# A change to a kernel

A Trainium2 kernel in raw Bass for eight cores. Each change is traced through the code before it is run; then its result is given, and at the end why.

## The inputs

From the reference program:

~~~python
D_MODEL = 2048
BATCH = 1
SEQ = 8192
DEPTH = 1
DEC_BATCH = 32
DEC_SEQ = 4
PAST_LEN = 16384
D_MIX = D_MODEL
D_ATTN = D_MIX // 2
D_CHUNK = D_MIX - D_ATTN
HEAD_DIM = 64
N_HEADS_A = D_ATTN // HEAD_DIM
CHUNK = 128
GROUP_WIDTH_B = 128
N_GROUPS_B = D_CHUNK // GROUP_WIDTH_B
DILATIONS = ((128, 1), (512, 4), (2048, 16))
MAX_WINDOW = 2048
BLOCK = 128
ROPE_THETA = 10000.0
EPS = 1e-6
NEG_INF = -1e30
SPLITS = (D_ATTN, 2 * D_ATTN, 3 * D_ATTN, 4 * D_ATTN, 4 * D_ATTN + D_CHUNK, 4 * D_ATTN + 2 * D_CHUNK)
D_IN = 4 * D_ATTN + 3 * D_CHUNK
def setup_inputs(seed: int = 0) -> dict:
    key = jax.random.key(seed)
    ks = jax.random.split(key, 14)
    wb = min(MAX_WINDOW, PAST_LEN)
    nrm = jax.random.normal
    f32 = jnp.float32
    return {
        'x_prompt': nrm(ks[0], (BATCH, SEQ, D_MODEL), f32),
        'x_sample': nrm(ks[1], (DEC_BATCH, DEC_SEQ, D_MODEL), f32),
        'cache_k': nrm(ks[2], (DEPTH, DEC_BATCH, wb, N_HEADS_A, HEAD_DIM), f32),
        'cache_v': nrm(ks[3], (DEPTH, DEC_BATCH, wb, N_HEADS_A, HEAD_DIM), f32),
        'norm_g': 1.0 + 0.02 * nrm(ks[4], (DEPTH, D_MODEL), f32),
        'w_in': nrm(ks[5], (DEPTH, D_MODEL, D_IN), f32) * D_MODEL ** -0.5,
        'ln_g': 1.0 + 0.02 * nrm(ks[6], (DEPTH, D_CHUNK), f32),
        'ln_b': 0.02 * nrm(ks[7], (DEPTH, D_CHUNK), f32),
        'w_s': nrm(ks[8], (DEPTH, N_GROUPS_B, CHUNK, CHUNK), f32) * CHUNK ** -0.5,
        'b_s': 1.0 + 0.02 * nrm(ks[9], (DEPTH, N_GROUPS_B, CHUNK), f32),
        'w_out': nrm(ks[10], (DEPTH, D_MIX, D_MODEL), f32) * D_MIX ** -0.5,
        'final_g': 1.0 + 0.02 * nrm(ks[11], (D_MODEL,), f32),
    }
~~~

## The kernel

This version passes the check below. Parts that the changes do not touch are left out, as marked.

~~~python
import numpy as np
from contextlib import ExitStack
import concourse.bass as bass
import concourse.mybir as mybir
from concourse.bass_utils import run_bass_kernel_spmd
F32, BF16 = mybir.dt.float32, mybir.dt.bfloat16
AF = mybir.ActivationFunctionType
ALU = mybir.AluOpType
AX = mybir.AxisListType
NCORES = 8
D = 2048
DIN = 7168
TOWN = 1024
THALO = 2048
EPS = 1e-6
SCALE = 0.125
C_Q, C_K, C_V, C_GA, C_U, C_VC, C_GB = 0, 1024, 2048, 3072, 4096, 5120, 6144
def sl(start, n, step):
    return slice(start, start + (n - 1) * step + 1, step)
class Arena:
    def __init__(self, ap, nwords):
        self.ap = ap
        self.n = nwords
        self.p = 0
    def f32(self, n):
        self.p = (self.p + 15) // 16 * 16
        a = self.ap[:, self.p:self.p + n]
        self.p += n
        assert self.p <= self.n, ("arena overflow", self.p, self.n)
        return a
    def bf(self, n):
        assert n % 2 == 0
        return self.f32(n // 2).bitcast(BF16)
def blk_rows(n):
    if n < 24:
        return 128, (n % 8) * 128
    return 16, 1024
PIECES = [C_K, C_K + 512, C_V, C_V + 512, C_VC, C_VC + 512, C_U, C_U + 512, C_Q, C_Q + 512]
SLOT = [1, 2, 0, 3, 1, 2, 0, 1, 2, 0]
SLOT_USE = [SLOT[:p].count(SLOT[p]) for p in range(10)]
PREV_PIECE = [max([q for q in range(p) if SLOT[q] == SLOT[p]], default=None) for p in range(10)]
CBLK = [24] + list(range(16, 24))
TSPLIT = ((0, 352), (352, 344), (696, 344))
def tile_list():
    def nat(n, p):
        return (p, n, blk_rows(n)[1], blk_rows(n)[0])
# ... lines 47 to 56 left out
TILES = tile_list()
NT = len(TILES)
LAST_OF_P = [max(k for k, t in enumerate(TILES) if t[0] == p) for p in range(10)]
FIRST_OF_P = [min(k for k, t in enumerate(TILES) if t[0] == p) for p in range(10)]
ROPES = [k for k, t in enumerate(TILES) if t[0] in (0, 1, 8, 9)]
ROPE_OF = {k: r for r, k in enumerate(ROPES)}
NKR = sum(1 for k in ROPES if TILES[k][0] < 2)
KVT = [k for k, t in enumerate(TILES) if t[0] < 4]
VSCR = [k for k in KVT if TILES[k][0] >= 2 and TILES[k][1] < 24]
VSCR_OF = {k: i for i, k in enumerate(VSCR)}
OWN = [k for k in KVT if TILES[k][1] >= 16]
OWN_OF = {k: i for i, k in enumerate(OWN)}
OWNK = [k for k in OWN if TILES[k][0] < 2]
OWNV = [k for k in OWN if TILES[k][0] >= 2]
LAST_READ = {n: max(k for k in KVT if TILES[k][1] == n) for n in range(25)}
LAST_ROPE_OF_BLK = {n: max(ROPE_OF[k] for k in KVT if TILES[k][1] == n and TILES[k][0] < 2) for n in range(25)}
MULS = [k for k, t in enumerate(TILES) if t[0] in (6, 7)]
MUL_OF = {k: q for q, k in enumerate(MULS)}
FIRST_MID = next(k for k, t in enumerate(TILES) if t[1] == 8)
GCOLS = [('b', 0), ('b', 1)]
# ... lines 77 to 79 left out
GTILES = [(kind, c, t0, nt) for (kind, c) in GCOLS for (t0, nt) in TSPLIT]
NG = len(GTILES)
GPIECES = [(kind, 2 * q) for q in range(4) for kind in ('b', 'a')]
GPIECE_LAST = [max(g for g, t in enumerate(GTILES) if t[0] == kind and t[1] in (c, c + 1)) for (kind, c) in GPIECES]
def order_p():
    ev = [('W', 0), ('W', 1)]
    st = dict(x=0, s=0, t=0, fr=0)
    def build(n):
        while st['x'] <= min(n + 2, 24):
            ev.append(('X', st['x']))
            st['x'] += 1
            if st['x'] <= 2:
                ev.append(('S', st['s']))
                st['s'] += 1
        while st['s'] <= min(n + 1, 24):
            ev.append(('S', st['s']))
            st['s'] += 1
        ev.append(('T', n))
        st['t'] = n + 1
    roped = []
    muls = []
    for k, (p, b, t0, nt) in enumerate(TILES):
# ... lines 102 to 112 left out
        ev.append(('N', k))
        if roped and k - roped[0] >= 2:
            ev.append(('F', ROPE_OF[roped.pop(0)]))
        ev.append(('E', k))
        if k in ROPE_OF:
            roped.append(k)
        for q in range(4, 10):
            if k == LAST_OF_P[PREV_PIECE[q]] + 1:
                ev.append(('W', q))
        if FIRST_MID <= k and (k - FIRST_MID) % 9 == 0 and (k - FIRST_MID) // 9 < 8:
            ev.append(('PC', (k - FIRST_MID) // 9))
        if k == LAST_OF_P[7] + 4:
            ev.append(('PG', 0))
        if k == LAST_OF_P[8] + 1:
            ev.append(('PG', 1))
        if k == NT - 1:
            ev.append(('PG', 2))
        if k == LAST_OF_P[3]:
            while roped:
                ev.append(('F', ROPE_OF[roped.pop(0)]))
            ev.append(('CI', 0))
        if p in (4, 5):
            pos = CBLK.index(b)
            if p == 4 and pos >= 1:
                ev.append(('R', pos - 1))
# ... lines 138 to 151 left out
        if k == FIRST_OF_P[7]:
            ev.append(('TQ', 0))
    while roped:
        ev.append(('F', ROPE_OF[roped.pop(0)]))
    return ev
ORDERP = order_p()
def order_a():
    chunks = [(g, j) for g in range(NG - 3) for j in range(16)]
    ev, gpos, late, made = [], 0, [], 0
    ns, np_, su = 0, 0, []
    for u in range(160):
        h, i = u // 20, u % 20
        if h < 7 and i == 10:
            ev.append(('QZ', h + 1))
        ev.append(('QK', u))
        if ns < 32 and u >= 4 + 4.65 * ns and ns - np_ < 2:
            ev.append(('SQ', ns))
            su.append(u)
            ns += 1
        if made < len(late) and late[made][0] <= u:
            ev.append(('GY', late[made][1]))
            made += 1
        n = len(chunks) * (u + 1) // 160
        while gpos < n:
            g, j = chunks[gpos]
            m = min(n - gpos, 16 - j)
            ev.append(('G', g, j, j + m))
            gpos += m
            if j + m == 16:
                ev.append(('GE', g))
                late.append((u + 1, g))
        if u >= 2:
            ev.append(('PV', u - 2))
        if np_ < ns and u >= su[np_] + 2 and 2 <= gpos % 16 <= 11:
            ev.append(('SP', np_, gpos // 16))
            np_ += 1
            if np_ % 2 == 0 and np_ // 2 + 1 < 16:
                ev.append(('CL', np_ // 2 + 1))
            if np_ == 32:
                ev.append(('WO', 8))
        if h >= 1 and i == 1:
            ev.append(('XC', h - 1))
        if h >= 1 and i in (2, 3, 4):
            ev.append(('FIN', h - 1, i - 2))
        if late and made and u >= late[0][0] + (3 if GTILES[late[0][1]][0] == 'a' else 0):
            ev.append(('GM', late.pop(0)[1]))
            made -= 1
        if h >= 1 and i == 4:
            ev.append(('WO', h - 1))
        if gpos >= 16 * (GPIECE_LAST[5] + 1) and ('WO', 9) not in ev:
            ev.append(('WO', 9))
    ev += [('PV', 158), ('PV', 159), ('XC', 7)]
    ev += [('GY', g) for _, g in late[made:]]
    ev += [('GM', g) for _, g in late]
    for g in range(NG - 3, NG):
        ev += [('G', g, 0, 16), ('GE', g), ('GY', g)]
        if g == NG - 3:
            ev += [('FIN', 7, part) for part in range(3)]
    ev += [('GM', g) for g in range(NG - 3, NG)]
    assert np_ == 32, np_
    order = [e[0] + str(e[1]) for e in ev if e[0] in ('GE', 'GY', 'GM')]
    assert all(order.index('GY%d' % g) < order.index('GE%d' % (g + 1)) for g in range(NG - 1))
    assert all(order.index('GM%d' % g) < order.index('GY%d' % (g + 3)) for g in range(NG - 3))
    return ev
ORDERA = order_a()
SLOTS = [(e[0], e[1]) for e in ORDERA if e[0] in ('QK', 'SQ')]
SLOT_OF = {e: n for n, e in enumerate(SLOTS)}
SP_TILE = {e[1]: e[2] for e in ORDERA if e[0] == 'SP'}
SP_BEFORE = {g: max([it for it in SP_TILE if SP_TILE[it] < g], default=None) for g in range(NG)}
def build_program():
    nc = bass.Bass("TRN2", target_bir_lowering=False)
    def din(name, shape, dt=F32):
        return nc.dram_tensor(name, list(shape), dt, kind="ExternalInput").ap()
    def dout(name, shape, dt=F32):
        return nc.dram_tensor(name, list(shape), dt, kind="ExternalOutput").ap()
# ... lines 227 to 252 left out
    kscr = nc.dram_tensor("kscr", [4, 1024, 1024], BF16, kind="Internal").ap()
    vscr = nc.dram_tensor("vscr", [3072, 8 * 192], BF16, kind="Internal").ap()
    w_in_v = w_in.rearrange("(j p) c -> p j c", p=128)
    w_out_v = w_out.rearrange("(j p) c -> p j c", p=128)
    NW = 53200
    with ExitStack() as es:
        arena_t = es.enter_context(nc.sbuf_tensor("arena", [128, NW], F32))
        ps = es.enter_context(nc.psum_tensor("ps", [128, 4096], F32))
        psb = ps[:, :].bitcast(BF16)
        def sem(name):
            return es.enter_context(nc.semaphore(name))
        def sems(name, n):
            return [sem("%s%d" % (name, i)) for i in range(n)]
        A = Arena(arena_t, NW)
# ... lines 267 to 271 left out
        KT = A.bf(8 * 3072).rearrange("p (h t) -> p h t", h=8)
# ... lines 273 to 275 left out
        QTA = A.bf(8 * 1040).rearrange("p (h t) -> p h t", h=8)
        CT = A.bf(8 * 1040).rearrange("p (h t) -> p h t", h=8)
# ... lines 278 to 288 left out
        A.p = aq_mark
# ... lines 290 to 294 left out
        A.p = aq_mark
# ... lines 296 to 299 left out
        A.p = s3_mark
# ... lines 301 to 309 left out
        A.p = s3_mark
# ... lines 311 to 316 left out
        A.p = wm_mark
# ... lines 318 to 324 left out
        os_ = [A.f32(16) for _ in range(2)]
        assert A.p <= ln_mark
        A.p = ln_mark
        Vt = A.bf(37 * 192).rearrange("p (m c) -> p m c", m=37)
        KTsP = A.bf(8 * 128).rearrange("p (h t) -> p h t", h=8)
        A.p = s3_mark
        PTf = [A.bf(512) for _ in range(3)]
        QZ = [A.bf(2 * 1024).rearrange("p (e t) -> p e t", e=2) for _ in range(2)]
        rD = A.f32(1024)
        gx = A.f32(352)
        gc = A.f32(352)
        gy = [A.bf(352) for _ in range(3)]
        assert A.p <= wm_mark
        wg_marks = [r_mark + 4096, r_mark + 6144, r_mark + 8192]
        WG = []
        for a in wg_marks:
            A.p = a
            WG.append(A.bf(16 * 256).rearrange("p (j c) -> p j c", j=16))
        KTq, Vc, WoK = [], [], []
        for a in (r_mark + 10240, r_mark + 2048):
# ... lines 345 to 349 left out
        A.p = wg_marks[2]
        WoG = [A.bf(2048), A.bf(2048)]
        A.p = r_mark
        XYc = [A.f32(1024) for _ in range(2)]
        A.p = xnT_mark
# ... lines 355 to 357 left out
        A.p = ln_mark
        fgb = A.f32(2048)
        def wo_rows(j):
            if 8 <= j < 15:
                return [KT[:, j - 8, 0:1024], KT[:, j - 8, 1024:2048]]
            if j == 15 or j < 2:
                a = {15: 0, 0: 2, 1: 4}[j]
                return [KT[:, a, 2048:3072], KT[:, a + 1, 2048:3072]]
            r = WoK[j - 2] if j < 6 else WoG[j - 6]
            return [r[:, 0:1024], r[:, 1024:2048]]
        XY = ps[:, 0:2048].rearrange("p (e t) -> p e t", e=2)
# ... lines 369 to 416 left out
        s_qzc = sem("qz_copied")
        s_g = sem("gate_full")
        s_gex = sem("gate_exp_step")
        s_gf = sem("gate_bank_free")
        s_gm = sem("gate_mul_done")
        s_wg = sems("wg_in", 3)
        s_sgs = sem("gate_samp_done")
        s_sgm = sem("gate_samp_mul_done")
        s_xc = sem("acc_x_copied")
        s_yc = sem("acc_y_copied")
        s_gx = sem("gate_copied")
        s_qk = sem("qk_done")
        s_exp = sem("exp_done")
        s_pt = sem("pt_done")
        s_pv = sem("pv_done")
        s_ln = sem("ln_done")
        s_rd = sem("rd_done")
        s_fm = sem("fin_mul_done")
        s_kc = sems("kc_in", 2)
        s_vc = sems("vc_in", 2)
# ... lines 437 to 454 left out
        def x_src(n):
            if n < 16:
                return x_halo[n * 128:(n + 1) * 128, :]
            return x_own[(n - 16) * 128:(n - 15) * 128, :] if n < 24 else x_samp[:, :]
        def own_src(b):
            return x_own[b * 128:(b + 1) * 128, :] if b < 8 else x_samp[:, :]
        def own_rows(b):
            return 128 if b < 8 else 16
        def nbank(k):
            return ps[:, (4 + k % 2) * 512:(5 + k % 2) * 512]
        def pst_of(n):
            return psb[:, (n % 2) * 2048:(n % 2 + 1) * 2048].rearrange("p (j t) -> p j t", j=16)
        def pk_of(r):
            s = r % 2
            return psb[:, (6 + s) * 1024:(6 + s) * 1024 + 512].rearrange("p (i t) -> p i t", i=4)
        def rope_bufs(r):
            s = r % 2
            return (raw[s], rt[s], rtmp[s], rob[s]) if r < NKR else (rawq[s], rtq[s], rtmpq[s], robq[s])
        def rope_tab(k):
            p, n, t0, nt = TILES[k]
            return tabs[n % 8] if p < 2 else tabq[:, n - 16, :]
        def rope_dst(k):
            p, n, t0, nt = TILES[k]
            h4 = 4 * (p % 2)
            if p >= 8:
                return QTA[:, h4:h4 + 4, t0:t0 + nt]
            if n == 24:
                return KTs[:, h4:h4 + 4, 0:16]
            lt = n * 128 if n < 16 else 2048 + t0
            return KT[:, h4:h4 + 4, lt:lt + 128]
        def mix_ps(pos):
            return ps[:, (pos % 2) * 1024:(pos % 2) * 1024 + 8 * own_rows((pos - 1) % 9)].rearrange("p (g t) -> p g t", g=8)
        def ps_slot(n):
            return ps[:, (4 + n % 2) * 512:(5 + n % 2) * 512]
        def ps_unit(u):
            return ps_slot(SLOT_OF['QK', u])
        def ps_sample(it):
            return ps_slot(SLOT_OF['SQ', it])[:, 0:72].rearrange("p (m q) -> p m q", m=9)
        def gbank(g):
            return ps[:, (6 + g % 2) * 512:(6 + g % 2) * 512 + GTILES[g][3]]
        def sample_out(it):
            c = (6 + (SP_TILE[it] + 1) % 2) * 512
            return ps[:, c:c + 8], ps[:, c + 8:c + 16]
        def gpiece(g):
            kind, c, t0, nt = GTILES[g]
            return GPIECES.index((kind, c // 2 * 2)), 128 * (c % 2)
# ... lines 501 to 527 left out
        def unit_mask(u):
            i = u % 20
            return mtab[:, 0 if i < 4 else 1 if i == 4 else 2 if i < 12 else 3 if i < 16 else 4, :]
        def tensor_program(E):
            E.wait_ge(s_const, 32)
            for ev in ORDERP:
# ... lines 534 to 544 left out
                elif ev[0] == 'N':
# ... lines 546 to 553 left out
                    W = Wst[SLOT[p]]
# ... lines 555 to 591 left out
            for ev in ORDERA:
# ... lines 593 to 605 left out
                elif ev[0] == 'PV':
# ... lines 607 to 618 left out
                    for e in range(2):
                        for n, (vt, pc, oc) in enumerate(unit_values(u, e)):
                            ins = E.matmul(out=XY[:, e, oc], lhsT=Vt[:, vt, 64 * e:64 * e + 128], rhs=PTf[u % 3][:, pc], start=(u % 20 == 0 and n < 2), stop=False, skip_group_check=True)
                    ins.then_inc(s_pv, 1)
                elif ev[0] == 'G':
                    g, j0, j1 = ev[1], ev[2], ev[3]
                    kind, c, t0, nt = GTILES[g]
                    w, cs = gpiece(g)
                    if j0 == 0:
                        E.wait_ge(s_wg[w % 3], 16 * (w // 3 + 1))
                        if g >= 2:
                            E.wait_ge(s_gx, g - 1)
                        if SP_BEFORE[g] is not None:
                            E.wait_ge(s_sos, SP_BEFORE[g] + 1)
                    for j in range(j0, j1):
                        ins = E.matmul(out=gbank(g), lhsT=WG[w % 3][:, j, cs:cs + 128], rhs=xnT[:, j, t0:t0 + nt], start=(j == 0), stop=(j == 15))
                    if j1 == 16:
                        ins.then_inc(s_g, 1)
                elif ev[0] == 'SQ':
                    it = ev[1]
                    b, hp = it // 2 % 4, it // 8 * 2 + it % 2
# ... lines 640 to 647 left out
                elif ev[0] == 'SP':
                    it, g = ev[1], ev[2]
                    hp = it // 8 * 2 + it % 2
                    qi, sub, s = it // 2, it % 2, it % 2
                    pN, pD = sample_out(it)
                    E.wait_ge(s_sm, it + 1)
                    E.wait_ge(s_vc[qi % 2], 32 * (qi // 2 + 1))
                    if it >= 1:
                        E.wait_ge(s_sos, it)
                    if g >= 1:
                        E.wait_ge(s_gx, g)
                    for m in range(8):
                        E.matmul(out=pN, lhsT=Vc[qi % 2][:, m, 128 * sub:128 * sub + 128], rhs=PTs[s][:, m, :], start=(m == 0), stop=False)
                    E.matmul(out=pN, lhsT=Vs[0:16, hp * 128:hp * 128 + 128], rhs=PTs[s][0:16, 8, :], start=False, stop=True)
                    E.wait_ge(s_ssum, it + 1)
                    E.matmul(out=pD, lhsT=onesf, rhs=PTsum[s][:, 0:8], start=True, stop=True).then_inc(s_spv, 1)
            for b in range(9):
                nt = own_rows(b)
                if b == 0:
                    E.wait_ge(s_xc, 8)
                    E.wait_ge(s_yc, 8)
                if b == 1:
                    E.wait_ge(s_exp, len(SLOTS))
                    E.wait_ge(s_gx, NG)
                    E.wait_ge(s_sos, 32)
                if b >= 2:
                    E.wait_ge(s_yf, b - 1)
                po = ps[:, (b % 2) * 2048:(b % 2 + 1) * 2048]
                parts = [(q, j) for q in range(4) for j in range(8, 16)] + [(q, j) for q in range(4) for j in range(8)]
                if b >= 1:
                    parts = [(q, j % 16) for q in range(4) for j in range(8, 24)]
                for n, (q, j) in enumerate(parts):
                    if b == 0 and q == 0:
                        if j == 8:
                            E.wait_ge(s_gm, NG)
                            E.wait_ge(s_sgm, 1)
                        if j == 0:
                            E.wait_ge(s_fm, 32)
                        E.wait_ge(s_wo[j], 32 if j in (15, 0, 1) else 16)
                    lh = QTA[:, j, b * 128:b * 128 + nt] if j < 8 else CT[:, j - 8, b * 128:b * 128 + nt]
# ... lines 688 to 690 left out
        def scalar_program(E):
            for ev in ORDERP:
                if ev[0] == 'S':
# ... lines 694 to 697 left out
                    if n >= 2:
                        E.wait_ge(s_tr, n - 1)
                    E.activation(out=xn[n % 2][0:nt, :], in_=xst[n % 2][0:nt, :], func=AF.Square, accum_out=sm[0:nt, c0:c0 + 1]).then_inc(s_ssq, 1)
                    E.wait_ge(s_ms, n + 1)
                    E.activation(out=sm[0:nt, c0 + 2:c0 + 3], in_=sm[0:nt, c0 + 1:c0 + 2], func=AF.Sqrt).then_inc(s_sd, 1)
                elif ev[0] == 'T':
                    n = ev[1]
                    nt, tok0 = blk_rows(n)
                    E.wait_ge(s_tr, n + 1)
                    if 8 <= n < 24:
                        E.wait_ge(s_nat, LAST_READ[n - 8] + 1)
                    E.activation(out=xnT[:, 0:8, tok0:tok0 + nt], in_=pst_of(n)[:, 0:8, 0:nt], func=AF.Copy).then_inc(s_xa, 1)
                elif ev[0] == 'F':
                    r = ev[1]
                    nt = TILES[ROPES[r]][3]
                    E.wait_ge(s_ktr, r + 1)
                    if r == NKR:
                        E.wait_ge(s_vcn, 8)
                        E.wait_ge(s_vcs, 16)
                    E.activation(out=rope_dst(ROPES[r]), in_=pk_of(r)[:, :, 0:nt], func=AF.Copy).then_inc(s_kt, 1)
                elif ev[0] == 'E':
                    k = ev[1]
# ... lines 720 to 722 left out
                    if k in ROPE_OF:
# ... lines 724 to 727 left out
                        if r == NKR:
                            E.wait_ge(s_mix, 9)
                        E.activation(out=rope_bufs(r)[0][0:nt, :], in_=nbank(k)[0:nt, :], func=AF.Copy).then_inc(s_natf, 1)
                    elif p < 4:
                        if k in VSCR_OF:
# ... lines 733 to 735 left out
                            if v >= 2:
                                E.wait_ge(s_vs[v % 2], 16 * (v // 2))
                            E.activation(out=vbf[v % 2][:, :, 0:3:2, :], in_=nbank(k).rearrange("p (h e c) -> p h e c", h=4, e=2), func=AF.Copy).then_inc(s_vbf, 1)
                            if n < 16:
                                E.wait_ge(s_vbf, v + 1)
                        else:
                            E.activation(out=Vs[0:16, cc:cc + 512], in_=nbank(k)[0:16, :], func=AF.Copy).then_inc(s_vsd2, 1)
                        if k in OWN_OF:
                            o = OWN_OF[k]
                            if o >= 3:
                                E.wait_ge(s_of[o % 3], 16 * (o // 3))
                            E.activation(out=of[o % 3][0:nt, :], in_=nbank(k)[0:nt, :], func=AF.Copy).then_inc(s_vf, 1)
                            E.wait_ge(s_vf, OWNV.index(k) + 1)
                        E.sem_inc(s_natf, 1)
                    elif p < 6:
# ... lines 751 to 759 left out
                    else:
# ... lines 761 to 763 left out
                        if q >= 5:
                            E.wait_ge(s_tm, q - 4)
                        E.activation(out=sil[q % 5][:, 0:nt], in_=nbank(k)[:, 0:nt], func=AF.Gelu_apprx_tanh).then_inc(s_natf, 1)
                elif ev[0] == 'R':
                    pos = ev[1]
                    nt = own_rows((pos - 1) % 9)
                    c0 = 48 + 8 * (pos % 2)
                    E.wait_ge(s_vst, 4 * pos + 4)
                    E.activation(out=sm[0:nt, c0 + 6:c0 + 7], in_=sm[0:nt, c0 + 5:c0 + 6], func=AF.Sqrt).then_inc(s_vsd, 1)
                    if pos == 1:
                        E.wait_ge(s_vsf, 1)
                        E.wait_ge(s_xfree, 1)
                        E.activation(out=vcn[0:16, 8, :], in_=vco[0][0:16, :], func=AF.Copy).then_inc(s_vns, 1)
            for ev in ORDERA:
                if ev[0] == 'QK':
# ... lines 779 to 782 left out
                    if u >= 3:
                        E.wait_ge(s_pv, u - 2)
                    E.activation(out=PTf[u % 3], in_=ps_unit(u), func=AF.Exp, scale=SCALE).then_inc(s_exp, 1)
                elif ev[0] == 'XC':
                    hp = ev[1]
                    E.wait_ge(s_pv, 20 * (hp + 1))
                    if hp >= 1:
                        E.wait_ge(s_fm, 4 * hp)
                    E.activation(out=XYc[0], in_=XY[:, 0, :], func=AF.Copy).then_inc(s_xc, 1)
                elif ev[0] == 'FIN' and ev[2] == 0:
                    hp = ev[1]
                    E.wait_ge(s_xc, hp + 1)
                    if hp >= 1:
                        E.wait_ge(s_fm, 4 * hp)
                    E.activation(out=rD[0:64, :], in_=XYc[0][64:128, :], func=AF.Ln).then_inc(s_ln, 1)
                elif ev[0] == 'FIN' and ev[2] == 1:
                    hp = ev[1]
                    E.wait_ge(s_yc, hp + 1)
                    E.activation(out=rD[64:128, :], in_=XYc[1][0:64, :], func=AF.Ln).then_inc(s_ln, 1)
                elif ev[0] == 'FIN':
                    hp = ev[1]
                    E.wait_ge(s_ln, 2 * hp + 2)
                    E.activation(out=rD, in_=rD, func=AF.Exp, scale=-1.0).then_inc(s_rd, 1)
                elif ev[0] == 'GE':
                    g = ev[1]
                    nt = GTILES[g][3]
                    x = gx[:, 0:nt]
                    E.wait_ge(s_gx, g + 1)
                    if g >= 1:
                        E.wait_ge(s_gf, g)
                    E.activation(out=x, in_=gc[:, 0:nt], func=AF.Exp, scale=-1.0).then_inc(s_gex, 1)
                    E.wait_ge(s_gex, 3 * g + 1)
                    E.activation(out=x, in_=x, func=AF.Ln, bias=1.0).then_inc(s_gex, 1)
                    E.wait_ge(s_gex, 3 * g + 2)
                    E.activation(out=x, in_=x, func=AF.Exp, scale=-1.0).then_inc(s_gex, 1)
                elif ev[0] == 'SQ':
                    it = ev[1]
                    s = it % 2
                    E.wait_ge(s_qk, SLOT_OF['SQ', it] + 1)
                    if it >= 2:
                        E.wait_ge(s_spv, it - 1)
                    E.activation(out=PTs[s], in_=ps_sample(it), func=AF.Exp, scale=SCALE).then_inc(s_exp, 1)
            for b in range(9):
                nt = own_rows(b)
                s = b % 2
                c = 20 + 4 * s
                E.wait_ge(s_yf, b + 1)
                E.activation(out=xst3[s][0:nt, :], in_=yf[s][0:nt, :], func=AF.Square, accum_out=sm[0:nt, c:c + 1]).then_inc(s_yss, 1)
                E.wait_ge(s_yms, b + 1)
                E.activation(out=sm[0:nt, c + 2:c + 3], in_=sm[0:nt, c + 1:c + 2], func=AF.Sqrt).then_inc(s_ysd, 1)
        def vector_program(E):
            E.wait_ge(s_gbc, 16)
            for ev in ORDERP:
                if ev[0] == 'S':
# ... lines 837 to 839 left out
                    E.wait_ge(s_ssq, n + 1)
                    E.tensor_scalar(out=sm[0:nt, c0 + 1:c0 + 2], in0=sm[0:nt, c0:c0 + 1], scalar1=1.0 / D, scalar2=EPS, op0=ALU.mult, op1=ALU.add).then_inc(s_ms, 1)
                    E.wait_ge(s_sd, n + 1)
                    E.reciprocal(out=sm[0:nt, c0 + 3:c0 + 4], in_=sm[0:nt, c0 + 2:c0 + 3]).then_inc(s_rstd, 1)
                    E.wait_ge(s_rstd, n + 1)
                    E.scalar_tensor_tensor(out=xn[n % 2][0:nt, :], in0=xst[n % 2][0:nt, :], scalar=sm[0:nt, c0 + 3:c0 + 4], in1=gbc[0:nt, :],
                                           op0=ALU.mult, op1=ALU.mult).then_inc(s_xn, 1)
                elif ev[0] == 'T':
                    n = ev[1]
# ... lines 849 to 853 left out
                elif ev[0] == 'E' and ev[1] in ROPE_OF:
# ... lines 855 to 861 left out
                    SN = tb[0:nt, 64:96].unsqueeze(1).to_broadcast([nt, 8, 32])
                    SP = tb[0:nt, 96:128].unsqueeze(1).to_broadcast([nt, 8, 32])
# ... lines 864 to 868 left out
                    if r >= 2:
                        E.wait_ge(s_rob, r - 1)
                        ok = [o for o in OWNK if ROPE_OF[o] <= r - 2]
                        if ok:
                            E.wait_ge(s_rof, len(ok))
                    E.tensor_tensor(out=tm4[0:nt, :, 0, :], in0=rw4[0:nt, :, 1, :], in1=SN, op=ALU.mult).then_inc(s_rtmp, 1)
                    E.tensor_tensor(out=tm4[0:nt, :, 1, :], in0=rw4[0:nt, :, 0, :], in1=SP, op=ALU.mult).then_inc(s_rtmp, 1)
                    E.wait_ge(s_rt, r + 1)
                    E.wait_ge(s_rtmp, 2 * r + 2)
# ... lines 878 to 880 left out
                elif ev[0] == 'E' and TILES[ev[1]][0] == 5:
# ... lines 882 to 888 left out
                    E.wait_ge(s_vst, 4 * pos + 1)
                    E.tensor_scalar(out=sm[0:nt, c0 + 3:c0 + 4], in0=sm[0:nt, c0 + 2:c0 + 3], scalar1=1.0 / 1024, scalar2=None, op0=ALU.mult).then_inc(s_vst, 1)
                    E.wait_ge(s_vst, 4 * pos + 2)
                    if pos == 0:
# ... lines 893 to 905 left out
                    E.wait_ge(s_vsq, pos + 1)
                    E.tensor_scalar(out=sm[0:nt, c0 + 5:c0 + 6], in0=sm[0:nt, c0 + 4:c0 + 5], scalar1=1.0 / 1024, scalar2=EPS, op0=ALU.mult, op1=ALU.add).then_inc(s_vst, 1)
                elif ev[0] == 'R':
                    pos = ev[1]
# ... lines 910 to 915 left out
                    E.scalar_tensor_tensor(out=vco[pos % 2][0:nt, :], in0=vcc[pos % 2][0:nt, :], scalar=sm[0:nt, c0 + 7:c0 + 8], in1=lng[0:nt, :],
                                           op0=ALU.mult, op1=ALU.mult).then_inc(s_vco, 1)
                elif ev[0] == 'M':
                    pos = ev[1]
# ... lines 920 to 930 left out
                elif ev[0] == 'D':
# ... lines 932 to 937 left out
                    c = CT[:, 4 * (p % 2) + cb, t0:t0 + nt]
                    E.tensor_tensor(out=c, in0=c, in1=sil[q % 5][:, 0:nt], op=ALU.mult).then_inc(s_tm, 1)
            E.memset(QsBD.rearrange("p b h q -> p (b h q)"), 0.0).then_inc(s_qs, 1)
            E.wait_ge(s_kt, len(ROPES))
            E.memset(QZ[0][64:128, 0], 0.0).then_inc(s_qz, 1)
            E.memset(QZ[0][0:64, 1], 0.0).then_inc(s_qz, 1)
            for h in range(2):
                E.tensor_copy(out=QZ[0][64 * h:64 * h + 64, h], in_=QTA[64 * h:64 * h + 64, 0, 0:1024]).then_inc(s_qzc, 1)
            E.memset(KTsP.rearrange("p h t -> p (h t)"), 0.0).then_inc(s_qs, 1)
            E.wait_ge(s_qs, 2)
            for b in range(4):
                E.tensor_copy(out=QsBD[0:64, b, :, 0:4], in_=QTA[0:64, :, 1024 + 4 * b:1028 + 4 * b]).then_inc(s_qs, 1)
                E.tensor_copy(out=QsBD[64:128, b, :, 4:8], in_=QTA[64:128, :, 1024 + 4 * b:1028 + 4 * b]).then_inc(s_qs, 1)
            E.tensor_copy(out=KTsP[:, :, 0:16], in_=KTs).then_inc(s_qs, 1)
            E.wait_ge(s_mkin, 16)
            E.wait_ge(s_mtin, 16)
            for ev in ORDERA:
                if ev[0] == 'QZ':
# ... lines 956 to 960 left out
                        E.wait_ge(s_qk, SLOT_OF['QK', 20 * hp - 21] + 1)
                    for e in range(2):
                        E.tensor_copy(out=QZ[hp % 2][64 * e:64 * e + 64, e], in_=QTA[64 * e:64 * e + 64, hp, 0:1024]).then_inc(s_qzc, 1)
                elif ev[0] == 'XC':
                    hp = ev[1]
                    E.wait_ge(s_pv, 20 * (hp + 1))
                    if hp >= 1:
                        E.wait_ge(s_fm, 4 * hp)
                    E.tensor_copy(out=XYc[1], in_=XY[:, 1, :]).then_inc(s_yc, 1)
                elif ev[0] == 'GE':
                    g = ev[1]
                    nt = GTILES[g][3]
                    E.wait_ge(s_g, g + 1)
                    if g >= 1:
                        E.wait_ge(s_gf, g)
                    E.tensor_copy(out=gc[:, 0:nt], in_=gbank(g)).then_inc(s_gx, 1)
                elif ev[0] == 'QK':
                    u = ev[1]
                    E.wait_ge(s_exp, SLOT_OF['QK', u] + 1)
                    E.tensor_tensor(out=PTf[u % 3], in0=PTf[u % 3], in1=unit_mask(u), op=ALU.mult).then_inc(s_pt, 1)
                elif ev[0] == 'GY':
                    g = ev[1]
                    nt = GTILES[g][3]
                    E.wait_ge(s_gex, 3 * g + 3)
                    if g >= 3:
                        E.wait_ge(s_gm, g - 2)
                    E.tensor_tensor(out=gy[g % 3][:, 0:nt], in0=gc[:, 0:nt], in1=gx[:, 0:nt], op=ALU.mult).then_inc(s_gf, 1)
                elif ev[0] == 'GM':
                    g = ev[1]
                    kind, c, t0, nt = GTILES[g]
                    y = gy[g % 3][:, 0:nt]
                    E.wait_ge(s_gf, g + 1)
                    if kind == 'b':
                        a = CT[:, c, t0:t0 + nt]
                        E.tensor_tensor(out=a, in0=a, in1=y, op=ALU.mult).then_inc(s_gm, 1)
                    else:
                        E.wait_ge(s_fm, 4 * (c + 1))
                        nq = min(nt, 1024 - t0)
                        if nq < nt:
                            E.tensor_copy(out=SGs[:, c, :], in_=y[:, nq:nt]).then_inc(s_sgs, 1)
                        a = QTA[:, c, t0:t0 + nq]
                        E.tensor_tensor(out=a, in0=a, in1=y[:, 0:nq], op=ALU.mult).then_inc(s_gm, 1)
                elif ev[0] == 'SQ':
                    it = ev[1]
                    b, s = it // 2 % 4, it % 2
                    E.wait_ge(s_exp, SLOT_OF['SQ', it] + 1)
                    E.tensor_tensor(out=PTs[s], in0=PTs[s], in1=masks[:, b], op=ALU.mult).then_inc(s_sm, 1)
                    E.wait_ge(s_sm, it + 1)
                    E.tensor_reduce(out=PTsum[s][:, 0:8], in_=PTs[s].rearrange("p m q -> p q m"), axis=AX.X, op=ALU.add).then_inc(s_ssum, 1)
                elif ev[0] == 'SP':
# ... lines 1011 to 1016 left out
                    if it >= 2:
                        E.wait_ge(s_sout, 2 * (it - 1))
                    E.tensor_tensor(out=os_[s][:, 0:8], in0=pN, in1=rDs[s][:, 0:8], op=ALU.mult).then_inc(s_sos, 1)
            E.wait_ge(s_sgs, 8)
            E.wait_ge(s_sout, 64)
            E.tensor_tensor(out=QTA[:, :, 1024:1040], in0=QTA[:, :, 1024:1040], in1=SGs, op=ALU.mult).then_inc(s_sgm, 1)
            E.wait_ge(s_fg, 16)
            for b in range(9):
# ... lines 1025 to 1033 left out
                E.wait_ge(s_yss, b + 1)
                E.tensor_scalar(out=sm[0:nt, c + 1:c + 2], in0=sm[0:nt, c:c + 1], scalar1=1.0 / D, scalar2=EPS, op0=ALU.mult, op1=ALU.add).then_inc(s_yms, 1)
                E.wait_ge(s_ysd, b + 1)
                E.reciprocal(out=sm[0:nt, c + 3:c + 4], in_=sm[0:nt, c + 2:c + 3]).then_inc(s_yr, 1)
                E.wait_ge(s_yr, b + 1)
                E.scalar_tensor_tensor(out=yf[s][0:nt, :], in0=yf[s][0:nt, :], scalar=sm[0:nt, c + 3:c + 4], in1=fgb[0:nt, :],
                                       op0=ALU.mult, op1=ALU.mult).then_inc(s_yn, 1)
        def load_gate(E, w):
            kind, c = GPIECES[w]
            c0 = (C_GB if kind == 'b' else C_GA) + 128 * c
            E.dma_start(out=WG[w % 3], in_=w_in_v[:, :, c0:c0 + 256]).then_inc(s_wg[w % 3], 16)
        def load_cache_v(E, qi):
            cs = slice(256 * (qi // 4), 256 * (qi // 4) + 256)
            E.dma_start(out=Vc[qi % 2][:, 0:4, :], in_=cv[qi % 4, 1536:2048, cs].rearrange("(i r) c -> i r c", r=4)).then_inc(s_vc[qi % 2], 16)
            E.dma_start(out=Vc[qi % 2][:, 4:8, :], in_=cv[qi % 4, :, cs].rearrange("(i r) c -> i r c", r=16)[:, 0:4]).then_inc(s_vc[qi % 2], 16)
        def load_cache_kt(E, qi):
            cs = slice(256 * (qi // 4), 256 * (qi // 4) + 256)
            E.dma_start_transpose(out=KTq[qi % 2], in_=kscr[qi % 4, :, cs]).then_inc(s_kc[qi % 2], 16)
        def cast_cache(E, b, part):
            if part == 0:
                E.dma_start(out=kscr[b, 0:512, :].rearrange("(r i) c -> r i c", r=4), in_=ck[b, 1536:2048, :].rearrange("(i r) c -> r i c", r=4)).then_inc(s_pck, 16)
            else:
                E.dma_start(out=kscr[b, 512:1024, :].rearrange("(r i) c -> r i c", r=4), in_=ck[b].rearrange("(i r) c -> r i c", r=16)[0:4]).then_inc(s_pck, 16)
        def gpsimd_program(E):
# ... lines 1058 to 1061 left out
            for ev in ORDERP:
# ... lines 1063 to 1069 left out
                elif ev[0] == 'E' and ev[1] in ROPE_OF:
# ... lines 1071 to 1074 left out
                    C = rope_tab(k)[0:nt, 0:64].unsqueeze(1).to_broadcast([nt, 8, 64])
# ... lines 1076 to 1082 left out
                    E.tensor_tensor(out=rt_.rearrange("p (h f) -> p h f", h=8)[0:nt], in0=raw_.rearrange("p (h f) -> p h f", h=8)[0:nt], in1=C,
                                    op=ALU.mult).then_inc(s_rt, 1)
                    if k in OWN_OF:
                        o = OWN_OF[k]
# ... lines 1087 to 1124 left out
            for ev in ORDERA:
                if ev[0] == 'CL':
                    qi = ev[1]
                    E.wait_ge(s_spv, 2 * (qi - 1))
                    load_cache_v(E, qi)
                elif ev[0] == 'SP':
                    it = ev[1]
                    b, hp, s = it // 2 % 4, it // 8 * 2 + it % 2, it % 2
                    E.wait_ge(s_sos, it + 1)
                    for e in range(2):
                        a = QTA[64 * e:64 * e + 64, hp, 1024 + 4 * b:1028 + 4 * b]
                        E.tensor_copy(out=a, in_=os_[s][64 * e:64 * e + 64, 4 * e:4 * e + 4]).then_inc(s_sout, 1)
                elif ev[0] == 'FIN' and ev[2] == 2:
                    hp = ev[1]
                    E.wait_ge(s_rd, hp + 1)
                    for e in range(2):
                        npp = slice(64 * e, 64 * e + 64)
                        for par in range(2):
                            cs = slice(512 * par, 512 * par + 512)
                            E.tensor_tensor(out=QTA[npp, hp, sl(par, 512, 2)], in0=XYc[e][npp, cs], in1=rD[npp, cs], op=ALU.mult).then_inc(s_fm, 1)
                elif ev[0] == 'GE':
                    for w in range(3, 8):
                        if ev[1] == GPIECE_LAST[w - 3] + 1:
                            E.wait_ge(s_g, GPIECE_LAST[w - 3] + 1)
                            load_gate(E, w)
                elif ev[0] == 'WO':
                    if ev[1] < 7:
                        E.wait_ge(s_qk, SLOT_OF['QK', 20 * ev[1] + 19] + 1)
                    elif ev[1] == 8:
                        E.wait_ge(s_spv, 32)
                    else:
                        E.wait_ge(s_g, GPIECE_LAST[5] + 1)
                    for j in {0: (8,), 1: (9, 15), 2: (10,), 3: (11, 0), 4: (12,), 5: (13, 1), 6: (14,), 8: (2, 3, 4, 5), 9: (6, 7)}[ev[1]]:
                        halves = wo_rows(j)
# ... lines 1159 to 1161 left out
                        else:
                            whole = KT[:, j - 8, 0:2048] if j >= 8 else WoK[j - 2] if j < 6 else WoG[j - 6]
                            E.dma_start(out=whole, in_=w_out_v[:, j, :]).then_inc(s_wo[j], 16)
        def load_v(E, hp, part):
            cs = slice(hp * 192, hp * 192 + 192)
            if part == 0:
                E.dma_start(out=Vt[:, 0:16, :], in_=vscr[0:2048, cs].rearrange("(k r) c -> k r c", r=16)).then_inc(s_vin[0], 16)
            elif part == 1:
                E.dma_start(out=Vt[:, 16:25, :], in_=vscr[1920:3072, cs].rearrange("(m p) c -> p m c", p=128)).then_inc(s_vin[1], 16)
            else:
                for m in range(3):
                    E.dma_start(out=Vt[:, 25 + 4 * m:29 + 4 * m, :], in_=vscr[1536 + 512 * m:2048 + 512 * m, cs].rearrange("(k r) c -> k r c", r=4)).then_inc(s_vin[2], 16)
        def sync_program(E):
            E.dma_start(out=gbc, in_=norm_g.partition_broadcast(128)).then_inc(s_gbc, 16)
            for ev in ORDERP:
# ... lines 1177 to 1185 left out
                elif ev[0] == 'E':
# ... lines 1187 to 1193 left out
                    if k in OWN_OF:
                        o = OWN_OF[k]
                        if p < 2:
                            dst = k_own[t0:t0 + 128, cc:cc + 512] if n < 24 else k_samp[:, cc:cc + 512]
                            E.wait_ge(s_rof, OWNK.index(k) + 1)
                        else:
                            dst = v_own[t0:t0 + 128, cc:cc + 512] if n < 24 else v_samp[:, cc:cc + 512]
                            E.wait_ge(s_vf, OWNV.index(k) + 1)
                        E.dma_start(out=dst, in_=of[o % 3][0:nt, :]).then_inc(s_of[o % 3], 16)
                elif ev[0] == 'CI':
# ... lines 1204 to 1233 left out
            E.dma_start(out=fgb, in_=final_g.partition_broadcast(128)).then_inc(s_fg, 16)
            E.wait_ge(s_g, NG)
            for b in range(11):
                if b < 9:
# ... lines 1238 to 1252 left out
        def _(E):
            tensor_program(E)
        @block.scalar
        def _(E):
            scalar_program(E)
        @block.vector
        def _(E):
            vector_program(E)
        @block.gpsimd
        def _(E):
            gpsimd_program(E)
        @block.sync
        def _(E):
            sync_program(E)
# ... lines 1267 to 1280 left out
        cs, sn = np.cos(ang).astype(np.float32), np.sin(ang).astype(np.float32)
# ... lines 1282 to 1286 left out
    gpos = 1024 * c - 2048 + np.arange(3072)
# ... lines 1288 to 1313 left out
_CACHE = {}
def kernel(x_prompt, x_sample, cache_k, cache_v, norm_g, w_in, ln_g, ln_b, w_s, b_s, w_out, final_g):
# ... lines 1316 to 1358 left out
    R = res.results
# ... lines 1360 to 1369 left out
~~~

## The check

Each version is built for the chip and then run in the instruction-level simulator with its race detector on. The run must end, and the outputs must be finite and agree with the reference within bounds. A version can fail by a data race, a semaphore race, a deadlock, NaN or inf, wrong values, a read of memory that it has not written, or a refusal by the build. The simulator fills memory that was never written with NaN and refuses most reads of bytes that still belong to an earlier tile. The race detector takes semaphore waits and drains, with what follows from them, as order. Queue order serves between TensorE's matmuls and transposes, except in the row-tile case below; on another engine it does not order a compute instruction's write after an earlier compute instruction's read, whatever the distance. It also counts as data races, when nothing orders them, two engines on one PSUM bank and 32-partition quadrant, reads included; two matmuls from different row tiles of one tiling mode into one bank and quadrant; and two Pool instructions in which different Q7 cores both read or both write the same 16 partitions, the cores being counted from each operand's start partition. A wait on an engine's compute instruction covers its earlier compute instructions. Most reads of SBUF or PSUM bytes last written under another tensor's name are refused, padding included.

## Change 1, to the kernel above

~~~diff
--- before.py
+++ after.py
@@ -119,8 +119,8 @@
         for q in range(4, 10):
             if k == LAST_OF_P[PREV_PIECE[q]] + 1:
                 ev.append(('W', q))
-        if FIRST_MID <= k and (k - FIRST_MID) % 9 == 0 and (k - FIRST_MID) // 9 < 8:
-            ev.append(('PC', (k - FIRST_MID) // 9))
+        if FIRST_MID <= k and (k - FIRST_MID) % 6 == 0 and (k - FIRST_MID) // 6 < 8:
+            ev.append(('PC', (k - FIRST_MID) // 6))
         if k == LAST_OF_P[7] + 4:
             ev.append(('PG', 0))
         if k == LAST_OF_P[8] + 1:
@@ -158,7 +158,7 @@
 def order_a():
     chunks = [(g, j) for g in range(NG - 3) for j in range(16)]
     ev, gpos, late, made = [], 0, [], 0
-    ns, np_, su = 0, 0, []
+    ns, np_, su, ngy = 0, 0, [], 0
     for u in range(160):
         h, i = u // 20, u % 20
         if h < 7 and i == 10:
@@ -171,6 +171,7 @@
         if made < len(late) and late[made][0] <= u:
             ev.append(('GY', late[made][1]))
             made += 1
+            ngy += 1
         n = len(chunks) * (u + 1) // 160
         while gpos < n:
             g, j = chunks[gpos]
@@ -182,7 +183,7 @@
                 late.append((u + 1, g))
         if u >= 2:
             ev.append(('PV', u - 2))
-        if np_ < ns and u >= su[np_] + 2 and 2 <= gpos % 16 <= 11:
+        if np_ < ns and u >= su[np_] + 3 and 2 <= gpos % 16 <= 11 and ngy >= gpos // 16:
             ev.append(('SP', np_, gpos // 16))
             np_ += 1
             if np_ % 2 == 0 and np_ // 2 + 1 < 16:
@@ -193,6 +194,8 @@
             ev.append(('XC', h - 1))
         if h >= 1 and i in (2, 3, 4):
             ev.append(('FIN', h - 1, i - 2))
+        if h >= 1 and i in (6, 7):
+            ev.append(('FM', h - 1, i - 6))
         if late and made and u >= late[0][0] + (3 if GTILES[late[0][1]][0] == 'a' else 0):
             ev.append(('GM', late.pop(0)[1]))
             made -= 1
@@ -206,11 +209,13 @@
     for g in range(NG - 3, NG):
         ev += [('G', g, 0, 16), ('GE', g), ('GY', g)]
         if g == NG - 3:
-            ev += [('FIN', 7, part) for part in range(3)]
+            ev += [('FIN', 7, part) for part in range(3)] + [('FM', 7, e) for e in range(2)]
     ev += [('GM', g) for g in range(NG - 3, NG)]
     assert np_ == 32, np_
     order = [e[0] + str(e[1]) for e in ev if e[0] in ('GE', 'GY', 'GM')]
-    assert all(order.index('GY%d' % g) < order.index('GE%d' % (g + 1)) for g in range(NG - 1))
+    assert all(order.index('GY%d' % g) < order.index('GE%d' % (g + 2)) for g in range(NG - 2))
+    closed = {e[1]: n for n, e in enumerate(ev) if e[0] == 'FM'}
+    assert all(closed[GTILES[e[1]][1]] < n for n, e in enumerate(ev) if e[0] == 'GM' and GTILES[e[1]][0] == 'a')
     assert all(order.index('GM%d' % g) < order.index('GY%d' % (g + 3)) for g in range(NG - 3))
     return ev
 ORDERA = order_a()
@@ -331,8 +336,7 @@
         PTf = [A.bf(512) for _ in range(3)]
         QZ = [A.bf(2 * 1024).rearrange("p (e t) -> p e t", e=2) for _ in range(2)]
         rD = A.f32(1024)
-        gx = A.f32(352)
-        gc = A.f32(352)
+        gx = [A.f32(352) for _ in range(2)]
         gy = [A.bf(352) for _ in range(3)]
         assert A.p <= wm_mark
         wg_marks = [r_mark + 4096, r_mark + 6144, r_mark + 8192]
@@ -424,7 +428,6 @@
         s_sgm = sem("gate_samp_mul_done")
         s_xc = sem("acc_x_copied")
         s_yc = sem("acc_y_copied")
-        s_gx = sem("gate_copied")
         s_qk = sem("qk_done")
         s_exp = sem("exp_done")
         s_pt = sem("pt_done")
@@ -627,7 +630,7 @@
                     if j0 == 0:
                         E.wait_ge(s_wg[w % 3], 16 * (w // 3 + 1))
                         if g >= 2:
-                            E.wait_ge(s_gx, g - 1)
+                            E.wait_ge(s_gf, g - 1)
                         if SP_BEFORE[g] is not None:
                             E.wait_ge(s_sos, SP_BEFORE[g] + 1)
                     for j in range(j0, j1):
@@ -655,7 +658,7 @@
                     if it >= 1:
                         E.wait_ge(s_sos, it)
                     if g >= 1:
-                        E.wait_ge(s_gx, g)
+                        E.wait_ge(s_gf, g)
                     for m in range(8):
                         E.matmul(out=pN, lhsT=Vc[qi % 2][:, m, 128 * sub:128 * sub + 128], rhs=PTs[s][:, m, :], start=(m == 0), stop=False)
                     E.matmul(out=pN, lhsT=Vs[0:16, hp * 128:hp * 128 + 128], rhs=PTs[s][0:16, 8, :], start=False, stop=True)
@@ -668,7 +671,7 @@
                     E.wait_ge(s_yc, 8)
                 if b == 1:
                     E.wait_ge(s_exp, len(SLOTS))
-                    E.wait_ge(s_gx, NG)
+                    E.wait_ge(s_gf, NG)
                     E.wait_ge(s_sos, 32)
                 if b >= 2:
                     E.wait_ge(s_yf, b - 1)
@@ -806,11 +809,11 @@
                 elif ev[0] == 'GE':
                     g = ev[1]
                     nt = GTILES[g][3]
-                    x = gx[:, 0:nt]
-                    E.wait_ge(s_gx, g + 1)
-                    if g >= 1:
-                        E.wait_ge(s_gf, g)
-                    E.activation(out=x, in_=gc[:, 0:nt], func=AF.Exp, scale=-1.0).then_inc(s_gex, 1)
+                    x = gx[g % 2][:, 0:nt]
+                    E.wait_ge(s_g, g + 1)
+                    if g >= 2:
+                        E.wait_ge(s_gf, g - 1)
+                    E.activation(out=x, in_=gbank(g), func=AF.Exp, scale=-1.0).then_inc(s_gex, 1)
                     E.wait_ge(s_gex, 3 * g + 1)
                     E.activation(out=x, in_=x, func=AF.Ln, bias=1.0).then_inc(s_gex, 1)
                     E.wait_ge(s_gex, 3 * g + 2)
@@ -967,24 +970,24 @@
                     if hp >= 1:
                         E.wait_ge(s_fm, 4 * hp)
                     E.tensor_copy(out=XYc[1], in_=XY[:, 1, :]).then_inc(s_yc, 1)
-                elif ev[0] == 'GE':
-                    g = ev[1]
-                    nt = GTILES[g][3]
-                    E.wait_ge(s_g, g + 1)
-                    if g >= 1:
-                        E.wait_ge(s_gf, g)
-                    E.tensor_copy(out=gc[:, 0:nt], in_=gbank(g)).then_inc(s_gx, 1)
                 elif ev[0] == 'QK':
                     u = ev[1]
                     E.wait_ge(s_exp, SLOT_OF['QK', u] + 1)
                     E.tensor_tensor(out=PTf[u % 3], in0=PTf[u % 3], in1=unit_mask(u), op=ALU.mult).then_inc(s_pt, 1)
+                elif ev[0] == 'FM':
+                    hp, e = ev[1], ev[2]
+                    npp = slice(64 * e, 64 * e + 64)
+                    E.wait_ge(s_rd, hp + 1)
+                    for par in range(2):
+                        cs = slice(512 * par, 512 * par + 512)
+                        E.tensor_tensor(out=QTA[npp, hp, sl(par, 512, 2)], in0=XYc[e][npp, cs], in1=rD[npp, cs], op=ALU.mult).then_inc(s_fm, 1)
                 elif ev[0] == 'GY':
                     g = ev[1]
                     nt = GTILES[g][3]
                     E.wait_ge(s_gex, 3 * g + 3)
                     if g >= 3:
                         E.wait_ge(s_gm, g - 2)
-                    E.tensor_tensor(out=gy[g % 3][:, 0:nt], in0=gc[:, 0:nt], in1=gx[:, 0:nt], op=ALU.mult).then_inc(s_gf, 1)
+                    E.tensor_tensor(out=gy[g % 3][:, 0:nt], in0=gbank(g), in1=gx[g % 2][:, 0:nt], op=ALU.mult).then_inc(s_gf, 1)
                 elif ev[0] == 'GM':
                     g = ev[1]
                     kind, c, t0, nt = GTILES[g]
@@ -1134,14 +1137,6 @@
                     for e in range(2):
                         a = QTA[64 * e:64 * e + 64, hp, 1024 + 4 * b:1028 + 4 * b]
                         E.tensor_copy(out=a, in_=os_[s][64 * e:64 * e + 64, 4 * e:4 * e + 4]).then_inc(s_sout, 1)
-                elif ev[0] == 'FIN' and ev[2] == 2:
-                    hp = ev[1]
-                    E.wait_ge(s_rd, hp + 1)
-                    for e in range(2):
-                        npp = slice(64 * e, 64 * e + 64)
-                        for par in range(2):
-                            cs = slice(512 * par, 512 * par + 512)
-                            E.tensor_tensor(out=QTA[npp, hp, sl(par, 512, 2)], in0=XYc[e][npp, cs], in1=rD[npp, cs], op=ALU.mult).then_inc(s_fm, 1)
                 elif ev[0] == 'GE':
                     for w in range(3, 8):
                         if ev[1] == GPIECE_LAST[w - 3] + 1:
~~~

### Trace

1. Hunks in order.
- `order_p`: the `PC` spacing goes from 9 tiles to 6.
- `order_a`: counter `ngy` added; `SP` now needs `su + 3` and `ngy >= gpos // 16`; new `FM` events at i = 6, 7 and at the end; the asserts change.
- Arena: `gx` and `gc` become `gx[0..1]`. Semaphore `s_gx` goes.
- Tensor engine: `G`, `SP` and the b == 1 projection wait on `s_gf` instead of `s_gx`.
- Scalar `GE`: exp reads `gbank(g)` in PSUM banks 6/7 and writes `gx[g % 2]`.
- Vector: the copy to `gc` is gone; `FM` does the `QTA` multiply; `GY` reads PSUM.
- Pool: the `FIN` part 2 multiply is removed.

2. `PC`: 8 events at offsets 0..42 instead of 0..63, so all eight still occur. They presumably drive `cast_cache`, which moves DRAM to DRAM into `kscr` with `s_pck`. The Pool handler is left out. The count is unchanged and nothing printed ties a cast to a tile.

3. Does `assert np_ == 32` still hold? Tiles 0..44 give 720 chunks, and with v = u + 1 the position is floor(4.5v).
- Its value mod 16 for v = 1, 2, 3.. is 4, 9, 13, 2, 6, 11, 15, 4, 8, 13, 1, 6, 10, 15, 3, 8, 12...
- On a unit that crosses a tile boundary, GY of the finished tile is not yet emitted, since `late` holds u + 1. That unit is now barred.
- Allowed v mod 32: 1, 2, 5, 6, 9, 12, 13, 16, 19, 20, 23, 26, 27, 30, 31. The largest gap is 3.
- So each SP comes by su + 5. SQ(n-2) is about 9 units before SQ(n), so `ns - np_ < 2` never delays SQ. SQ(31) is at u = 149 and its SP by 154. The count reaches 32.

4. Does the `closed` assert hold? The rest of `GCOLS` is left out. Under the order b0 b1 a0 a1.., GM of a1 would sit near u = 39, before XC(1) at 41. The old vector queue would then have hung on `s_fm`, so that order contradicts the passing code.
- An interleaved order such as b0 b1 a0 b2 a1 b3.. a6 a7 fits the printed pieces and the tail. Then a0 has GE(6) at u = 24 and GM at 28, while FM(0) is at 26, 27.
- a1: GE(12) at u = 46, GM at 50, FM(1) at 46, 47. a6: GE(42) at 152, GM at 156, FM(6) at 146, 147. a7 is tiles 45..47, whose GMs follow FM(7).
- Margins grow with c, so the assert is satisfiable. The exact lines are unseen.

5. The other asserts. GY(g) comes one unit after GE(g), and a tile takes about 3.5 units, so GY(g) precedes GE(g+2). GM against GY(g+3) is untouched by the new conditions.

6. Can queues deadlock? Each new wait is checked for pointing backwards in `ORDERA`.
- G(g) waits `s_gf >= g - 1`, that is GY(g-2): earlier.
- SP in tile g waits `s_gf >= g`, that is GY(g-1): `ngy >= gpos // 16` places it earlier.
- GE(g) waits GY(g-2): asserted.
- FM(hp) waits `s_rd >= hp + 1`, from FIN part 2 at i = 4, before i = 6. XC(hp) waits `s_fm >= 4*hp`, and FM(hp-1) is 14 units before it; XC(7) at the end needs 28 and FM(6) is at u = 147.
- Tail: GE45, GY45, FIN7, FM7, then G46 waiting on GY44. No cycle forms.

7. PSUM bank conflicts. `gbank(g)` is now held until GY(g).
- G(g+2) reuses it after `s_gf >= g + 1`. GY(g) waited `s_gex >= 3*g + 3`, behind the scalar read, so both reads are covered.
- SP in tile t uses bank 6 + (t+1) % 2, the bank of tile t-1, after `s_gf >= t`: GY(t-1) and GE(t-1) are finished.
- G(t+1) takes that bank after `s_sos >= SP_BEFORE + 1`, so the vector read of the sample ends first. GE(t+1) waits on G(t+1).
- While GE(t) and GY(t) read bank t % 2, the tensor engine writes only the other bank, because G(t+2) and SP in tile t+1 both wait on GY(t).
- Projection b == 1 writes banks 4..7 after `s_gf >= NG`; b == 0 uses banks 0..3.

8. `gx` reuse. GE(g) writes `gx[g % 2]` after GY(g-2) read it. The two in-place activations wait on `s_gex` at 3g+1 and 3g+2. GE(g+1) may increment `s_gex` before GY(g) tests it, but a scalar-only, monotone count stays valid. GY's output slot still waits on `s_gm`.

9. First write of the former `gc` bytes. They move from vector to scalar, so older phase accesses need an order.
- Scalar waits `s_g >= g + 1`. Before the end of G(0) at u = 3 the tensor engine has issued PV(0); its wait is left out, but it consumes PTf after the vector mask (`s_pt`), which follows all vector work of the first phase. That would carry the needed order to scalar.
- Space is equal: two 352-word buffers either way.

10. `FM` on vector: are its accesses ordered?
- `XYc[0]` and `rD` come from scalar, before `s_rd`. `XYc[1]` comes from vector; scalar waited `s_yc >= hp + 1` before `s_rd`.
- The `QTA` write follows the QZ(hp) read of the same bytes on the same queue, where queue order is not enough. The chain `s_qzc`, QK, exp, PV, XC, `s_ln`, `s_rd` is what would order it; the QK wait itself is left out.
- Refilling `XYc` waits `s_fm` on both engines, and rewriting `rD` is behind `s_fm >= 4*hp` in FIN part 0.
- GM of kind 'a' waits `s_fm >= 4*(c+1)`, a real read-after-write wait on its own engine.
- Pool's sample copies write columns 1024..1039, disjoint from 0..1023.

11. Removed Pool block: its wait `s_rd` went with it. Later Pool work, WO, CL and `load_gate`, carries its own `s_qk`, `s_spv` or `s_g` wait covering the overwritten bytes, and touches neither `rD` nor `XYc`.

12. Operand rules. The Trainium skill's page on PSUM allows at most one PSUM tensor input for a VectorE instruction; GY has `gbank(g)` and an SBUF `gx`. FM's two SBUF inputs both start at partition 64*e, the same quadrant, so the cross-quadrant hang on the VectorE page does not arise. Scalar reading fp32 PSUM is legal. The values are the same x / (1 + e^-x).

13. Weighing. No fault was found. The riskiest new access is SP's write into the bank that GE and GY read directly; `E.wait_ge(s_gf, g)` with the `ngy` condition closes it. Residual risk lies in the unseen `GCOLS` lines and left-out waits. The forecast is a pass.

Verdict before the run: it passes the check (chance of passing: 86 in 100).

### Result

The version passed the check. It also gave the right result on a Trainium2 chip.

## Why change 1 passed

A near version deadlocked:

~~~text
DeadlockException: Deadlock detected!
simulate(): machine quiescent with 5 timeline(s) still parked — deadlock:
  Core 0: DVE waits for PE, PE waits for DVE.
  Core 0: DVE is stuck at I-11020 (EventSemaphore, just before kernel.py:1017): s_pv_done (Sem189) is 0 and must be >= 1. PE I-4249 (Matmult, kernel.py:665) would add 1, but comes 11 instructions after I-4238, where PE is stuck; 31 more instructions would add to it.
[cut]
~~~

From that version to this one:

~~~diff
--- before.py
+++ after.py
@@ -159,5 +159,5 @@
     chunks = [(g, j) for g in range(NG - 3) for j in range(16)]
     ev, gpos, late, made = [], 0, [], 0
-    ns, np_, su = 0, 0, []
+    ns, np_, su, ngy = 0, 0, [], 0
     for u in range(160):
         h, i = u // 20, u % 20
@@ -172,4 +172,5 @@
             ev.append(('GY', late[made][1]))
             made += 1
+            ngy += 1
         n = len(chunks) * (u + 1) // 160
         while gpos < n:
@@ -180,8 +181,8 @@
             if j + m == 16:
                 ev.append(('GE', g))
-                late.append((u + 2, g))
+                late.append((u + 1, g))
         if u >= 2:
             ev.append(('PV', u - 2))
-        if np_ < ns and u >= su[np_] + 3 and 2 <= gpos % 16 <= 11:
+        if np_ < ns and u >= su[np_] + 3 and 2 <= gpos % 16 <= 11 and ngy >= gpos // 16:
             ev.append(('SP', np_, gpos // 16))
             np_ += 1
@@ -196,5 +197,5 @@
         if h >= 1 and i in (6, 7):
             ev.append(('FM', h - 1, i - 6))
-        if late and made and u >= late[0][0] + (2 if GTILES[late[0][1]][0] == 'a' else 0):
+        if late and made and u >= late[0][0] + (3 if GTILES[late[0][1]][0] == 'a' else 0):
             ev.append(('GM', late.pop(0)[1]))
             made -= 1
~~~

The riskiest place is the sample `SP` in gate tile t. It writes tile t-1's PSUM bank, so the tensor engine first runs `E.wait_ge(s_gf, g)`, which only `GY` of tile t-1 satisfies. `GY` and the vector half of `SP` share one in-order queue, so `GY` must be emitted first. `ngy >= gpos // 16` ensures that.

The near version lacked it and put `GY` two units after `GE`. At u = 7 the chunk position is 36, so `GE` of tile 1 and then `SP` 0 in tile 2 are emitted, but `GY` of tile 1 only at u = 9. The vector engine waits for `SP` 0's matmul, and that matmul waits for `s_gf >= 2`.

The message matches: from I-4238 to I-4249 is 11 instructions, namely eight matmuls, the `Vs` matmul, the `s_ssum` wait and the `pD` matmul. The parked instruction is therefore the `s_gf` wait, and 1 + 31 increments are the 32 `SP`s.

In the passing version `GY` of tile 1 comes at u = 8, `SP` 0 is barred at u = 7 and goes at u = 8. With `u + 1` alone, u = 7 would still precede it (not run). The rule comes from the code's event order and the message.

The trace in hindsight. The forecast was right. Step 6 decided it, with step 3: `SP` in tile g waits for `GY` of tile g-1, and the `ngy` condition puts that `GY` earlier, which is the cycle the near version ran into. Step 3's recount holds: the residues, the allowed units with largest gap 3, and `SQ` 31 at u = 149.



Step 4 rested on a guessed order of `GCOLS`; the passed build settles that the `closed` assert holds. Steps 2, 9 and 10 leaned on left-out lines (the `PC` handler, the `PV` wait, the `QK` wait). The pass settles those orders for the simulator's detector, and the chip run gave the right result.

To carry over. When a wait on one engine is moved to a later event of another engine's queue, check for each emitted event that the awaited one stands earlier in that queue than anything there that waits back. Check the first trips with real unit numbers.
